# Re-pacing of the FFN weight-split pipeline: finer unit steps, new pool assignment, reordered evacuation in the seven-product multiply, and earlier or deeper prefetch of the embedding data

A Trainium2 kernel in Tile, reviewed for correctness before it was run.

## The reference

~~~python
import math
import jax, jax.numpy as jnp
from jax import lax
import numpy as np
D_MODEL = 1024
BATCH = 1
SEQ = 512
DEPTH = 1
PLE_DIM = 256
D_FF = 2816
MLA_HEADS = 8
MLA_NOPE = 64
MLA_ROPE = 32
MLA_QK = MLA_NOPE + MLA_ROPE
MLA_V = 64
MLA_Q_RANK = 256
MLA_KV_RANK = 128
ROPE_THETA = 10000.0
DIFF_HEADS = 4
DIFF_QK = 64
DIFF_V = 2 * DIFF_QK
MIX_WIDTH = MLA_HEADS * MLA_V + DIFF_HEADS * DIFF_V
IN_SIZES = (MLA_Q_RANK, MLA_KV_RANK, MLA_ROPE,
            DIFF_HEADS * 2 * DIFF_QK, DIFF_HEADS * 2 * DIFF_QK, DIFF_HEADS * DIFF_V)
N_IN = sum(IN_SIZES)
IN_OFFSETS = [int(v) for v in np.cumsum(IN_SIZES)[:-1]]
Q_BLOCK = 128
EPS = 1e-6
kernel_name = "hybrid_mla_diffattn_macaron_encoder"
def rms_norm(x, g):
    xf = x.astype(jnp.float32)
    y = xf * lax.rsqrt(jnp.mean(xf * xf, axis=-1, keepdims=True) + EPS)
    return (y * g.astype(jnp.float32)).astype(x.dtype)
def swiglu(u, w_gate, w_up, w_down):
    return (jax.nn.silu(u @ w_gate) * (u @ w_up)) @ w_down
def rope_tables(S, dtype):
    pos = jnp.arange(S, dtype=jnp.float32)
    inv = ROPE_THETA ** (-jnp.arange(0, MLA_ROPE, 2, dtype=jnp.float32) / MLA_ROPE)
    ang = pos[:, None] * inv[None, :]
    ang = jnp.concatenate([ang, ang], axis=-1)
    return jnp.cos(ang).astype(dtype), jnp.sin(ang).astype(dtype)
def apply_rope(x, cos, sin):
    half = x.shape[-1] // 2
    rot = jnp.concatenate([-x[..., half:], x[..., :half]], axis=-1)
    return x * cos + rot * sin
def sweep_query_blocks(block_fn, qs):
    B, H, S, _ = qs[0].shape
    nb = S // Q_BLOCK
    blocks = tuple(q.reshape(B, H, nb, Q_BLOCK, q.shape[-1]).transpose(2, 0, 1, 3, 4) for q in qs)
    starts = jnp.arange(nb, dtype=jnp.int32) * Q_BLOCK
    out = lax.map(lambda a: block_fn(a[0], *a[1]), (starts, blocks))
    dv = out.shape[-1]
    return out.transpose(1, 0, 3, 2, 4).reshape(B, S, H * dv)
def mla_mixer(q_lat, kv_lat, k_rope, g_q_lat, w_q_up, g_kv_lat, w_kv_up, g_q, g_k, cos, sin):
    B, S, _ = q_lat.shape
    q = (rms_norm(q_lat, g_q_lat) @ w_q_up).reshape(B, S, MLA_HEADS, MLA_QK)
    kv = (rms_norm(kv_lat, g_kv_lat) @ w_kv_up).reshape(B, S, MLA_HEADS, MLA_NOPE + MLA_V)
    k_nope, v = kv[..., :MLA_NOPE], kv[..., MLA_NOPE:]
    q_nope = rms_norm(q[..., :MLA_NOPE], g_q[:MLA_NOPE])
    q_rot = apply_rope(rms_norm(q[..., MLA_NOPE:], g_q[MLA_NOPE:]), cos[:, None, :], sin[:, None, :])
    k_nope = rms_norm(k_nope, g_k[:MLA_NOPE])
    k_rot = apply_rope(rms_norm(k_rope, g_k[MLA_NOPE:]), cos, sin)
    q = jnp.concatenate([q_nope, q_rot], axis=-1).transpose(0, 2, 1, 3)
    k = jnp.concatenate([k_nope, jnp.broadcast_to(k_rot[:, :, None, :], (B, S, MLA_HEADS, MLA_ROPE))],
                        axis=-1).transpose(0, 2, 1, 3)
    v = v.transpose(0, 2, 1, 3)
    scale = MLA_QK ** -0.5
    def block(start, qb):
        s = jnp.einsum('bhqd,bhkd->bhqk', qb, k).astype(jnp.float32) * scale
        a = jax.nn.softmax(s, axis=-1)
        return jnp.einsum('bhqk,bhkd->bhqd', a.astype(v.dtype), v)
    return sweep_query_blocks(block, (q,))
def diff_mixer(qd, kd, vd, g_q, g_k, lq1, lk1, lq2, lk2, g_sub, slopes, lambda_init):
    B, S, _ = qd.shape
    q = rms_norm(qd.reshape(B, S, DIFF_HEADS, 2, DIFF_QK), g_q)
    k = rms_norm(kd.reshape(B, S, DIFF_HEADS, 2, DIFF_QK), g_k)
    q1 = q[:, :, :, 0].transpose(0, 2, 1, 3)
    q2 = q[:, :, :, 1].transpose(0, 2, 1, 3)
    k1 = k[:, :, :, 0].transpose(0, 2, 1, 3)
    k2 = k[:, :, :, 1].transpose(0, 2, 1, 3)
    v = vd.reshape(B, S, DIFF_HEADS, DIFF_V).transpose(0, 2, 1, 3)
    lam = (jnp.exp(jnp.sum(lq1.astype(jnp.float32) * lk1.astype(jnp.float32)))
           - jnp.exp(jnp.sum(lq2.astype(jnp.float32) * lk2.astype(jnp.float32))) + lambda_init)
    scale = DIFF_QK ** -0.5
    pos_k = jnp.arange(S, dtype=jnp.int32)
    def block(start, q1b, q2b):
        pos_q = start + jnp.arange(Q_BLOCK, dtype=jnp.int32)
        dist = jnp.abs(pos_q[:, None] - pos_k[None, :]).astype(jnp.float32)
        bias = -slopes[:, None, None] * dist
        a1 = jax.nn.softmax(jnp.einsum('bhqd,bhkd->bhqk', q1b, k1).astype(jnp.float32) * scale + bias, axis=-1)
        a2 = jax.nn.softmax(jnp.einsum('bhqd,bhkd->bhqk', q2b, k2).astype(jnp.float32) * scale + bias, axis=-1)
        a = a1 - lam * a2
        return jnp.einsum('bhqk,bhkd->bhqd', a.astype(v.dtype), v)
    o = sweep_query_blocks(block, (q1, q2)).reshape(B, S, DIFF_HEADS, DIFF_V)
    o = rms_norm(o, g_sub) * (1.0 - lambda_init)
    return o.reshape(B, S, DIFF_HEADS * DIFF_V)
def setup_inputs(seed: int = 0) -> dict:
    key = jax.random.key(seed)
    ks = jax.random.split(key, 32)
    f32 = jnp.float32
    def w(k, shape, fan_in):
        return jax.random.normal(k, shape, f32) * (fan_in ** -0.5)
    def gain(k, n):
        return 1.0 + 0.02 * jax.random.normal(k, (DEPTH, n), f32)
    return {
        "x": jax.random.normal(ks[0], (BATCH, SEQ, D_MODEL), f32),
        "p": jax.random.normal(ks[1], (DEPTH, BATCH, SEQ, PLE_DIM), f32),
        "g_ffn1": gain(ks[2], D_MODEL),
        "w_ffn1_gate": w(ks[3], (DEPTH, D_MODEL, D_FF), D_MODEL),
        "w_ffn1_up": w(ks[4], (DEPTH, D_MODEL, D_FF), D_MODEL),
        "w_ffn1_down": w(ks[5], (DEPTH, D_FF, D_MODEL), D_FF),
        "g_mix": gain(ks[6], D_MODEL),
        "w_in": w(ks[7], (DEPTH, D_MODEL, N_IN), D_MODEL),
        "g_q_lat": gain(ks[8], MLA_Q_RANK),
        "w_q_up": w(ks[9], (DEPTH, MLA_Q_RANK, MLA_HEADS * MLA_QK), MLA_Q_RANK),
        "g_kv_lat": gain(ks[10], MLA_KV_RANK),
        "w_kv_up": w(ks[11], (DEPTH, MLA_KV_RANK, MLA_HEADS * (MLA_NOPE + MLA_V)), MLA_KV_RANK),
        "g_mla_q": gain(ks[12], MLA_QK),
        "g_mla_k": gain(ks[13], MLA_QK),
        "g_diff_q": gain(ks[14], DIFF_QK),
        "g_diff_k": gain(ks[15], DIFF_QK),
        "lambda_q1": 0.1 * jax.random.normal(ks[16], (DEPTH, DIFF_QK), f32),
        "lambda_k1": 0.1 * jax.random.normal(ks[17], (DEPTH, DIFF_QK), f32),
        "lambda_q2": 0.1 * jax.random.normal(ks[18], (DEPTH, DIFF_QK), f32),
        "lambda_k2": 0.1 * jax.random.normal(ks[19], (DEPTH, DIFF_QK), f32),
        "g_diff_sub": gain(ks[20], DIFF_V),
        "w_out": w(ks[21], (DEPTH, MIX_WIDTH, D_MODEL), MIX_WIDTH),
        "g_ffn2": gain(ks[22], D_MODEL),
        "w_ffn2_gate": w(ks[23], (DEPTH, D_MODEL, D_FF), D_MODEL),
        "w_ffn2_up": w(ks[24], (DEPTH, D_MODEL, D_FF), D_MODEL),
        "w_ffn2_down": w(ks[25], (DEPTH, D_FF, D_MODEL), D_FF),
        "g_ple_in": gain(ks[26], D_MODEL),
        "w_ple_gate": w(ks[27], (DEPTH, D_MODEL, D_MODEL), D_MODEL),
        "b_ple_gate": 0.02 * jax.random.normal(ks[28], (DEPTH, D_MODEL), f32),
        "w_ple_proj": w(ks[29], (DEPTH, PLE_DIM, D_MODEL), PLE_DIM),
        "g_ple_out": gain(ks[30], D_MODEL),
    }
def reference(x, p, g_ffn1, w_ffn1_gate, w_ffn1_up, w_ffn1_down, g_mix, w_in, g_q_lat, w_q_up,
              g_kv_lat, w_kv_up, g_mla_q, g_mla_k, g_diff_q, g_diff_k, lambda_q1, lambda_k1,
              lambda_q2, lambda_k2, g_diff_sub, w_out, g_ffn2, w_ffn2_gate, w_ffn2_up, w_ffn2_down,
              g_ple_in, w_ple_gate, b_ple_gate, w_ple_proj, g_ple_out):
    S = x.shape[1]
    cos, sin = rope_tables(S, x.dtype)
    slopes = 2.0 ** (-8.0 * jnp.arange(1, DIFF_HEADS + 1, dtype=jnp.float32) / DIFF_HEADS)
    h = x
    for i in range(DEPTH):
        lambda_init = 0.8 - 0.6 * math.exp(-0.3 * i)
        h = h + 0.5 * swiglu(rms_norm(h, g_ffn1[i]), w_ffn1_gate[i], w_ffn1_up[i], w_ffn1_down[i])
        u = rms_norm(h, g_mix[i]) @ w_in[i]
        q_lat, kv_lat, k_rope, qd, kd, vd = jnp.split(u, IN_OFFSETS, axis=-1)
        o_mla = mla_mixer(q_lat, kv_lat, k_rope, g_q_lat[i], w_q_up[i], g_kv_lat[i], w_kv_up[i],
                          g_mla_q[i], g_mla_k[i], cos, sin)
        o_diff = diff_mixer(qd, kd, vd, g_diff_q[i], g_diff_k[i], lambda_q1[i], lambda_k1[i],
                            lambda_q2[i], lambda_k2[i], g_diff_sub[i], slopes, lambda_init)
        h = h + jnp.concatenate([o_mla, o_diff], axis=-1) @ w_out[i]
        h = h + 0.5 * swiglu(rms_norm(h, g_ffn2[i]), w_ffn2_gate[i], w_ffn2_up[i], w_ffn2_down[i])
        gate = jax.nn.sigmoid(rms_norm(h, g_ple_in[i]) @ w_ple_gate[i] + b_ple_gate[i])
        h = h + gate * rms_norm(p[i] @ w_ple_proj[i], g_ple_out[i])
    return h
_drawn_inputs = setup_inputs
def setup_inputs(seed=0):
    import zlib
    import numpy as np
    out = dict(_drawn_inputs(seed))
    spreads = {}
    factors = {'g_ffn1': 5.897,
     'g_mix': 3.41,
     'g_q_lat': 8.0,
     'g_kv_lat': 8.0,
     'g_mla_q': 8.0,
     'g_mla_k': 8.0,
     'g_diff_q': 6.588,
     'g_diff_k': 6.814,
     'g_diff_sub': 51.224,
     'g_ffn2': 8.0,
     'g_ple_in': 64.0,
     'b_ple_gate': 64.0,
     'g_ple_out': 54.64}
    for name, (base, spread) in spreads.items():
        noise = np.random.default_rng([zlib.crc32(name.encode()), seed]).standard_normal(out[name].shape)
        drawn = base * np.exp(spread * noise) if base else spread * noise
        out[name] = __import__('jax').numpy.asarray(drawn.astype(out[name].dtype))
    for name, factor in factors.items():
        out[name] = (out[name] * factor).astype(out[name].dtype)
    return out
~~~

## The kernel before

This version passed the check below.

Parts that the change does not touch are left out, as marked.

~~~python
import math
from contextlib import ExitStack
import concourse.bass as bass
import concourse.tile as tile
from concourse import mybir
from concourse._compat import with_exitstack
F32 = mybir.dt.float32
F32R = mybir.dt.float32r
AF = mybir.ActivationFunctionType
ALU = mybir.AluOpType
AX = mybir.AxisListType
P = 128
S = 512
DM = 1024
KT = DM // P
TT = S // P
DFF = 2816
NF = DFF // P
FGROUPS = ((0, 4, True), (4, 6, False), (10, 6, False), (16, 6, False))
RAWS = 3
HS = S // 2
NH = 8
NOPE = 64
ROPE = 32
QK = NOPE + ROPE
DH = 4
EPS = 1e-6
LAMBDA_INIT = 0.8 - 0.6 * math.exp(-0.3 * 0)
BLK = 1024
FILL_PRE = "TTTTTTTTTTTTTKTKTKTTT"
FILL_MID = "TKK"
FILL_STEPS = ("T", "TT", "TT", "TT", "T", "") + ("E", "") * 8
HEADS = "DDMDMDMMMMMM"
GC = {"ffn1": 0, "mix": 8, "ffn2": 16, "ple_in": 24, "ple_out": 32, "b_ple": 40,
      "q_lat": 48, "kv_lat": 50, "sub": 51, "dq": 52, "dk": 53, "mq": 54, "mk": 55}
NGC = 56
CC = {"ident": 0, "dist": 128, "cos": 1024, "sin": 1152, "ones": 1280, "invn": 1281, "epsq": 1284}
NCC = 1286
@with_exitstack
def encoder_layer(ctx, tc, xT, pT, wst, gcols, rows, consts, out):
    nc = tc.nc
    MM = nc.tensor.matmul
    const = ctx.enter_context(tc.tile_pool(name="const", bufs=1))
    sm = ctx.enter_context(tc.tile_pool(name="sm", bufs=4))
    nrm = ctx.enter_context(tc.tile_pool(name="nrm", bufs=1))
    rawp = ctx.enter_context(tc.tile_pool(name="rawp", bufs=RAWS))
    hlp = ctx.enter_context(tc.tile_pool(name="hlp", bufs=3))
    pgp = ctx.enter_context(tc.tile_pool(name="pgp", bufs=27))
    ET = mybir.EngineType
    ctx.enter_context(tc.manual_schedule(engines={ET.PE}))
    IN_ORDER = {ET.PE, ET.DVE, ET.Activation, ET.Pool}
    psp = ctx.enter_context(tc.tile_pool(name="psp", bufs=8, space=bass.MemoryType.PSUM))
    drp = ctx.enter_context(tc.tile_pool(name="drp", bufs=1, space=bass.MemoryType.DRAM))
    scope = {}
    def open_scope(**bufs):
        scope["stack"] = ExitStack()
        for k, n in bufs.items():
            scope[k] = scope["stack"].enter_context(tc.tile_pool(name=k, bufs=n, reuse_waits="tile"))
    def close_scope():
        scope["stack"].close()
    def t2(name, dt=F32):
        return scope["t2p"].tile([P, S], dt, tag="t2", name=name)
    def page(name, shape=(P, 2, S), dt=F32R, pool=None):
        return (pool or pgp).tile(list(shape), dt, tag="pg", name=name)
    def psum(name):
        return psp.tile([P, S], F32, tag="ps", name=name)
    UP = (768, 768, BLK)
    st = {"off": P * sum(UP), "raws": 0, "time": 0.0}
    def split(dst_h, dst_l, src):
        nc.scalar.copy(dst_h, src)
        nc.vector.tensor_sub(dst_l, src, dst_h.bitcast(F32))
    def sub(dst_l, src, dst_h):
        nc.vector.tensor_sub(dst_l, src, dst_h.bitcast(F32))
    def take(n):
        src = wst[st["off"]:st["off"] + P * n].rearrange("(p c) -> p c", p=P)
        st["off"] += P * n
        return src
    def raw_tile(name="raw"):
        return rawp.tile([P, BLK], F32, tag="raw", name=name)
    def hl_tile(which, name="hl", dt=F32R):
        return (hlp if which == 0 else scope["hlq"]).tile([P, 2, BLK], dt, tag="hl", name=name)
    held = [0, 0]
    class Chunk:
        def __init__(self, n, which=0):
            self.n, self.which = n, which
            self.loads = [self.load]
            self.steps = [(0.1, self.cast, 1), (1.2 * n / BLK, self.low, 0)]
        def load(self):
            self.raw = raw_tile()
            nc.sync.dma_start(out=self.raw[:, :self.n], in_=take(self.n))
        def cast(self):
            self.hl = hl_tile(self.which)
            nc.scalar.copy(self.hl[:, 0, :self.n], self.raw[:, :self.n])
        def low(self):
            c = slice(0, self.n)
            sub(self.hl[:, 1, c], self.raw[:, c], self.hl[:, 0, c])
            st["raws"] -= 1
            self.out = self.hl
        def release(self):
            held[self.which] -= 1
    class Unit:
        LO, HI = slice(0, S), slice(S, BLK)
        def __init__(self, which):
            self.which = which
            self.loads = [self.load_b, self.load_a]
            self.steps = [(0.0, self.sums, 0), (0.0, self.cast_a, 1), (1.2, self.cast_b, 1), (1.2, self.low_b, 0),
                          (0.0, self.cast_c, 0), (0.7, self.low_c, 0), (0.0, self.cast_s, 1), (1.2, self.low_s, 0)]
        def load_b(self):
            self.s0, self.s1 = take(BLK), take(BLK)
            self.rb, self.rc = raw_tile("rb"), t2("rc")
            nc.sync.dma_start(out=self.rb, in_=self.s1)
            nc.sync.dma_start(out=self.rc, in_=self.s0[:, self.LO])
        def load_a(self):
            self.ra = raw_tile("ra")
            nc.sync.dma_start(out=self.ra, in_=self.s0)
        def sums(self):
            nc.gpsimd.dma_start(out=self.rb[:, self.LO], in_=self.s1[:, self.HI], accum_op=ALU.add)
            nc.gpsimd.dma_start(out=self.rc, in_=self.s1[:, self.LO], accum_op=ALU.add)
        def cast_a(self):
            self.xa = hl_tile(self.which, "xa")
            nc.scalar.copy(self.xa[:, 0, :], self.ra)
        def cast_b(self):
            self.xb = hl_tile(self.which, "xb")
            nc.scalar.copy(self.xb[:, 0, :], self.rb)
            sub(self.xa[:, 1, :], self.ra, self.xa[:, 0, :])
        def low_b(self):
            ra, LO, HI = self.ra, self.LO, self.HI
            sub(self.xb[:, 1, :], self.rb, self.xb[:, 0, :])
            nc.gpsimd.tensor_add(ra[:, LO], ra[:, LO], self.rb[:, LO])
            nc.gpsimd.tensor_add(ra[:, HI], ra[:, HI], ra[:, LO])
            st["raws"] -= 1
        def cast_c(self):
            self.xc = page("xc")
            nc.scalar.copy(self.xc[:, 0, :], self.rc)
        def low_c(self):
            sub(self.xc[:, 1, :], self.rc, self.xc[:, 0, :])
        def cast_s(self):
            self.xs = hl_tile(self.which, "xs")
            nc.scalar.copy(self.xs[:, 0, :], self.ra)
        def low_s(self):
            sub(self.xs[:, 1, :], self.ra, self.xs[:, 0, :])
            st["raws"] -= 1
            xa, xb, xc, xs = self.xa, self.xb, self.xc, self.xs
            self.out = [(xa, 0), (xa, S), (xb, 0), (xb, S), (xc, 0), (xs, 0), (xs, S)]
        def release(self):
            held[self.which] -= 3
    items = []
    def ffn_items():
        for f0, n, plain in FGROUPS:
            if plain:
                items.extend(Chunk(BLK) for _ in range(2 * n))
            else:
                items.extend(Unit(u % 2) for u in range(n))
            items.extend(Chunk(n * P, 0 if m < KT // 2 else 1) for m in range(KT))
    ffn_items()
    items.extend(Chunk(2 * 416) for _ in range(4))
    items.extend(Chunk(BLK) for _ in range(12))
    items.extend(Chunk(BLK) for _ in range(2))
    items.extend(Chunk(BLK) for _ in range(8))
    ffn_items()
    items.extend(Chunk(BLK) for _ in range(KT))
    loads = [ld for it in items for ld in it.loads]
    loads.reverse()
    items.reverse()
    ready, used = [], []
    def load_ahead():
        while loads and st["raws"] < RAWS:
            st["raws"] += 1
            loads.pop()()
    def advance():
        if not items:
            return False
        it = items[-1]
        cost, fn, tiles = it.steps[0]
        if held[it.which] + tiles > 3:
            return False
        held[it.which] += tiles
        it.steps.pop(0)
        fn()
        st["time"] -= cost
        if not it.steps:
            ready.append(items.pop())
        load_ahead()
        return True
    def slot(us, ahead=3):
        st["time"] = min(st["time"] + us, 1.5)
        load_ahead()
        while st["time"] > 0 and len(ready) < ahead and advance():
            pass
    def nxt(ahead=0):
        if used:
            used.pop().release()
        load_ahead()
        while not ready:
            assert advance()
        it = ready.pop(0)
        used.append(it)
        while len(ready) < ahead and advance():
            pass
        return it.out
# ... lines 201 to 205 left out
    cst = const.tile([P, NCC], F32, name="cst")
    gc = const.tile([P, NGC], F32, name="gc")
    def pairs(name):
# ... lines 209 to 213 left out
        return out_
    zero = t2("zero")
    nc.vector.memset(zero[:, :P], 0.0)
    pw = psum("pw")
    for _ in range(10):
        MM(pw[:, :P], lhsT=zero[:, :P], rhs=zero[:, :P], start=True, stop=True)
    warm = const.tile([P, 1], F32, name="warm")
# ... lines 221 to 223 left out
    row = const.tile([P, 320], F32, name="row")
    ident = cst[:, CC["ident"]:CC["ident"] + P]
    ones = cst[:, CC["ones"]:CC["ones"] + 1]
    mhalf = const.tile([P, 64], F32, name="mhalf")
    nc.gpsimd.memset(mhalf, -0.5)
    def g(name, t=0):
        return gc[:, GC[name] + t:GC[name] + t + 1]
    def rsqrt(dst, src):
# ... lines 232 to 234 left out
        m = mhalf[:, :n]
        if len(src.shape) == 3:
            m = m.rearrange("p (a b) -> p a b", b=src.shape[2])
        nc.gpsimd.tensor_tensor(out=dst, in0=src, in1=m, op=ALU.pow)
    def rsqrt_act(dst, src):
        nc.scalar.activation(dst, src, AF.Sqrt)
        nc.vector.reciprocal(dst, dst)
        t = sm.tile(list(src.shape), F32, tag="nwt", name="nwt", bufs=2)
# ... lines 243 to 245 left out
        nc.vector.tensor_mul(dst, dst, t)
    def square_sum(acc, src, first, eng=None):
        if first:
            nc.scalar.activation(acc, src, AF.Square)
        else:
            sq = t2("sq")
            nc.scalar.activation(sq, src, AF.Square)
            (eng or nc.gpsimd).tensor_add(acc, acc, sq)
    def bcast_cols(ps, r4):
        for j in range(TT):
            nc.tensor.transpose(out=ps[:, j * P:(j + 1) * P],
                                in_=r4[:, j:j + 1].broadcast_to([P, P]), identity=ident)
    def col_rsqrt(acc, n, cs=None):
# ... lines 259 to 261 left out
        v4 = sm.tile([P, TT], F32, tag="v4", name="v4")
        if cs is None:
            nc.vector.tensor_scalar(v4, ps[:, :TT], 1.0 / n, EPS, op0=ALU.mult, op1=ALU.add)
        else:
            nc.vector.scalar_tensor_tensor(out=v4, in0=ps[:, :TT], scalar=1.0 / n, in1=cs,
                                           op0=ALU.mult, op1=ALU.mult)
            nc.vector.tensor_mul(v4, v4, cs)
            nc.vector.tensor_scalar_add(v4, v4, EPS)
        r4 = sm.tile([P, TT], F32, tag="r4", name="r4")
        rsqrt(r4, v4)
        if cs is not None:
            nc.gpsimd.tensor_mul(r4, r4, cs)
        return r4
    def row_bcast(r4, rbc=None):
        ps = psum("ps_bc")
        bcast_cols(ps, r4)
        if rbc is None:
            rbc = nrm.tile([P, S], F32, tag="rbc", name="rbc")
        nc.scalar.copy(rbc, ps)
        return rbc
    class Norm:
        def __init__(self, name, eng=None):
# ... lines 284 to 286 left out
            self.acc = nrm.tile([P, S], F32, tag="acc", name="acc")
# ... lines 288 to 296 left out
        def square(self, t):
            square_sum(self.acc, h[t], t == 0, self.eng)
    def mm3(ps, wh, wl, ah, al, start, stop, **kw):
        MM(ps, lhsT=wh, rhs=ah, start=start, stop=False, **kw)
        MM(ps, lhsT=wh, rhs=al, start=False, stop=False, **kw)
        MM(ps, lhsT=wl, rhs=ah, start=False, stop=stop, **kw)
    def proj(ps, w, acts, col0=0):
        n = len(acts)
        for k in range(n):
            c = slice((col0 + k) * P, (col0 + k + 1) * P)
            mm3(ps, w[:, 0, c], w[:, 1, c], acts[k][:, 0, :], acts[k][:, 1, :], k == 0, k == n - 1)
    n1 = Norm("ffn1")
    pe_dram = drp.tile([KT, P, S], F32, name="pe_dram")
    rpe = const.tile([P, TT], F32, name="rpe")
    first = []
    for _ in range(2):
        it = items.pop()
        loads.pop()
        it.raw, it.hl, it.src = raw_tile(), hl_tile(0), take(BLK)
        held[0] += 1
        first.append(it)
    def piece(it, a, b):
        nc.scalar.copy(it.hl[:, 0, a:b], it.raw[:, a:b])
        sub(it.hl[:, 1, a:b], it.raw[:, a:b], it.hl[:, 0, a:b])
    half = [(0, S), (S, BLK)]
    nc.scalar.dma_start(out=first[0].raw[:, :S], in_=first[0].src[:, :S])
    nc.scalar.activation(warm, warm, AF.Silu)
    nc.sync.dma_start(out=h[0], in_=xT[0])
    nc.sync.dma_start(out=first[1].raw[:, :S], in_=first[1].src[:, :S])
    for t in range(1, 4):
        nc.sync.dma_start(out=h[t], in_=xT[t])
    for it in first:
        nc.sync.dma_start(out=it.raw[:, S:], in_=it.src[:, S:])
    for t in range(4, KT):
        nc.sync.dma_start(out=h[t], in_=xT[t])
    st["raws"] = 2
    load_ahead()
    piece(first[0], 0, S)
    n1.add(0, False)
# ... lines 336 to 338 left out
    for it in first:
        piece(it, S, BLK)
    st["raws"] = 0
    for t in range(4, KT):
        n1.add(t, False)
    load_ahead()
    nc.sync.dma_start(out=cst, in_=consts)
    nc.sync.dma_start(out=row, in_=rows.partition_broadcast(P))
    early = [psum("ps_g"), psum("ps_u")]
    for k in range(KT):
        c = slice(k * P, (k + 1) * P)
        for ps, it in zip(early, first):
            mm3(ps, it.hl[:, 0, c], it.hl[:, 1, c], n1.act[k][:, 0, :], n1.act[k][:, 1, :], k == 0, k == KT - 1)
    while len(ready) < 1:
        advance()
    for t in range(KT):
        n1.square(t)
        if t == 3:
            slot(3.0)
    held[0] -= 2
    def pe_norm():
        pe_acc = t2("pe_acc")
        for m in range(KT):
            pe = t2("pel")
            nc.gpsimd.dma_start(out=pe, in_=pe_dram[m])
            square_sum(pe_acc, pe, m == 0)
            yield
        r4 = col_rsqrt(pe_acc, DM)
        nc.vector.tensor_copy(out=rpe, in_=r4)
        yield
    class Forms:
        N1, T2, N3, N4 = range(4)
        B11, B21, B22 = (0, 0), (4, 0), (4, HS)
        def __init__(self, name, rbc):
            self.name, self.rbc = name, rbc
            self.sa = [None] * KT
            self.pg = [[None] * 4 for _ in range(2)]
        def build(self, kp):
            def v(t):
                return t.rearrange("p (a b) -> p a b", b=HS)
            def put(i, src):
                pg_ = page(f"fm{i}")
                d = pg_.rearrange("p x (a b) -> p x a b", b=HS)
                split(d[:, 0], d[:, 1], src)
                self.pg[kp][i] = pg_
            y = hl_tile(1, "y", F32)
            ks = (2 * kp, 2 * kp + 1, 2 * kp + 4, 2 * kp + 5)
            for i, k in enumerate(ks):
                nc.vector.scalar_tensor_tensor(out=y[:, i // 2, (i % 2) * S:(i % 2 + 1) * S], in0=h[k],
                                               scalar=g(self.name, k), in1=self.rbc, op0=ALU.mult, op1=ALU.mult)
                yield
            q = [y[:, i].rearrange("p (a b) -> p a b", b=S) for i in range(2)]
            b11, b12 = q[0][:, :, :HS], q[0][:, :, HS:]
            b21, b22 = q[1][:, :, :HS], q[1][:, :, HS:]
            n1, t2_, n3, n4 = [v(t2(f"f{i}")) for i in range(4)]
            nc.gpsimd.tensor_sub(n1, b11, b12)
            nc.gpsimd.tensor_sub(n3, b12, b22)
            for i, k in enumerate(ks):
                self.sa[k] = page(f"sa{k}")
                split(self.sa[k][:, 0, :], self.sa[k][:, 1, :], y[:, i // 2, (i % 2) * S:(i % 2 + 1) * S])
                yield
            nc.vector.tensor_add(t2_, b22, n1)
            put(self.N1, n1)
            yield
            nc.vector.tensor_sub(n4, b21, t2_)
            put(self.T2, t2_)
            yield
            put(self.N3, n3)
            yield
            put(self.N4, n4)
            yield
        def at(self, i, k):
            if isinstance(i, tuple):
                c = slice(i[1], i[1] + HS)
                pg_ = self.sa[i[0] + k]
            else:
                c = slice((k % 2) * HS, (k % 2 + 1) * HS)
                pg_ = self.pg[k // 2][i]
            return pg_[:, 0, c], pg_[:, 1, c]
    MUL = 12 * 0.12
    def seven(forms, after=None):
        F_ = Forms
        A11, A12, S1, A22, S3, S2, S4 = nxt()
        r1, r2, r3 = psum("r1"), psum("r2"), psum("r3")
        q1, q2, q3 = t2("q1"), t2("q2"), t2("q3")
        lo, hi = slice(0, HS), slice(HS, S)
        def mul(r, left, i, start):
            x, c0 = left
            for k in range(4):
                c = slice(c0 + k * P, c0 + (k + 1) * P)
                bh, bl = forms.at(i, k)
                mm3(r[:, lo], x[:, 0, c], x[:, 1, c], bh, bl, start and k == 0, k == 3, skip_group_check=True)
        mul(r2, S2, F_.T2, True)
        slot(MUL)
        mul(r1, A11, F_.B11, True)
        nc.scalar.copy(q1[:, lo], r1[:, lo])
        nc.vector.tensor_sub(q1[:, hi], q1[:, lo], r2[:, lo])
        slot(MUL - 0.42)
        mul(r3, S1, F_.N1, True)
        nc.vector.tensor_add(q2[:, lo], r3[:, lo], q1[:, lo])
        slot(MUL - 0.42)
        mul(r2, S3, F_.N3, False)
        nc.vector.tensor_sub(q3[:, hi], r2[:, lo], q2[:, lo])
        slot(MUL - 0.42)
        mul(r1, A12, F_.B21, False)
        after(0, r1[:, lo])
        mul(r3, S4, F_.B22, False)
        nc.vector.tensor_add(q2[:, hi], r3[:, lo], q1[:, hi])
        after(1, q2[:, hi])
        mul(r2, A22, F_.N4, False)
        nc.vector.tensor_sub(q3[:, lo], r2[:, lo], q1[:, lo])
        after(2, q3)
    def ffn(norm, after, side=None, early=None):
        st_ = {}
        def put_ht(v, hts):
            ht = page("ht")
            split(ht[:, 0, :], ht[:, 1, :], v)
            hts.append(ht)
        def evac(psg, psu, hts):
            rbc = st_["rbc"]
            a = t2("a")
            nc.vector.tensor_mul(a, psg, rbc)
            nc.scalar.activation(a, a, AF.Silu)
            v = t2("v")
            nc.vector.tensor_mul(v, psu, rbc)
            nc.vector.tensor_mul(v, a, v)
            put_ht(v, hts)
        def pair(hts):
            a0 = t2("a0")
            box = {}
            def gate(i, c):
                if i < 2:
                    nc.scalar.activation(a0[:, i * HS:(i + 1) * HS], c, AF.Silu)
                    slot(MUL - 0.42 * i)
                else:
                    nc.scalar.activation(c, c, AF.Silu)
                    box["a1"] = c
                    slot(MUL - 0.42)
            def up(i, c):
                if i < 2:
                    nc.vector.tensor_mul(a0[:, i * HS:(i + 1) * HS], c, a0[:, i * HS:(i + 1) * HS])
                    slot(MUL - 0.42 * (i + 1))
                else:
                    nc.vector.tensor_mul(c, c, box["a1"])
                    put_ht(a0, hts)
                    put_ht(c, hts)
                    slot(MUL - 2.5)
            seven(forms, gate)
            seven(forms, up)
        forms = builder = None
        def build(n):
            for _ in range(n):
                if builder is not None:
                    next(builder, None)
        for gi, (f0, n, plain) in enumerate(FGROUPS):
            hts = []
            if plain:
                late = []
                for f in range(n):
                    if f == 0 and early is not None:
                        psg, psu = early
                    else:
                        psg = psum("ps_g")
                        proj(psg, nxt(), norm.act)
                        slot(5.4)
                        if f == 1:
                            st_["r4"] = col_rsqrt(norm.acc, DM)
                        build(2)
                        psu = psum("ps_u")
                        proj(psu, nxt(), norm.act)
                        slot(3.5)
                    late.append((psg, psu, hts))
                    if f == 1:
# ... lines 512 to 514 left out
                    if f > 0:
# ... lines 516 to 518 left out
                        build(3)
            else:
                build(99)
                for f in range(0, n, 2):
                    pair(hts)
            for m in range(KT):
                ps = psum("ps_d")
                proj(ps, nxt(), hts)
                nc.vector.scalar_tensor_tensor(out=h[m], in0=ps, scalar=0.5, in1=h[m],
                                               op0=ALU.mult, op1=ALU.add)
                last = gi == len(FGROUPS) - 1
                if last:
                    after(m)
                elif side is not None and gi > 0:
                    next(side, None)
                slot(0.68 * n - (1.5 if last else 0.75))
                build(2)
    nmix = Norm("mix")
    h_dram = drp.tile([KT, P, S], F32, name="h_dram")
    def after1(m):
        nmix.add(m)
        nc.scalar.dma_start(out=h_dram[m], in_=h[m])
    ffn(n1, after1, early=early)
    in_order.close()
# ... lines 543 to 553 left out
    def in_cols(ncol, evac):
        pss = [psum("ps_in") for tt in range(TT)]
        for kk in range(KT // 2):
            w = chunk()
            for tt in range(TT):
# ... lines 559 to 567 left out
                tick()
                yield 1.3
    lraw, lraw_pg = [], []
    segs = ((0, 256), (256, 384), (384, 416))
    lss = sm.tile([P, TT, 3], F32, tag="lss", name="lss", bufs=1)
    lr = sm.tile([P, TT, 3], F32, tag="lr", name="lr", bufs=1)
    invn = cst[:, CC["invn"]:CC["invn"] + 3]
    def evac_c0(tt, ps):
# ... lines 576 to 579 left out
        lraw.append(lr_)
        junk = t2("junk")
        nc.scalar.activation(junk[:, :416], lr_[:, :416], AF.Square)
        for i, (a, b) in enumerate(segs):
# ... lines 584 to 588 left out
    gcm = const.tile([P, 4], F32, name="gcm")
# ... lines 590 to 593 left out
    nc.vector.tensor_scalar_mul(gcm[:, 2:3], g("dq"), -64 ** -0.5)
    nc.vector.tensor_scalar_mul(gcm[:, 3:4], g("sub"), 1.0 - LAMBDA_INIT)
    trig = const.tile([P, 4, TT, ROPE], F32, name="trig")
    HR = ROPE // 2
    nc.vector.tensor_scalar_mul(row[:, :ROPE], row[:, :ROPE], 2.0 ** -0.5)
    for i in range(2):
        def gr(lo, hi):
            return row[:, i * ROPE + lo:i * ROPE + hi].unsqueeze(1).broadcast_to([P, TT, hi - lo])
        cosv = cst[:, CC["cos"]:CC["cos"] + TT * ROPE].rearrange("p (t r) -> p t r", r=ROPE)
        sinv = cst[:, CC["sin"]:CC["sin"] + TT * ROPE].rearrange("p (t r) -> p t r", r=ROPE)
        nc.gpsimd.tensor_mul(trig[:, 2 * i], cosv, gr(0, ROPE))
        nc.gpsimd.tensor_mul(trig[:, 2 * i + 1, :, :HR], sinv[:, :, :HR], gr(HR, ROPE))
        nc.gpsimd.tensor_mul(trig[:, 2 * i + 1, :, HR:], sinv[:, :, HR:], gr(0, HR))
    lam = const.tile([P, 4], F32, name="lam")
    lt = const.tile([P, 64], F32, name="lt")
# ... lines 609 to 615 left out
    def scale_rows(dst, src, col):
        nc.gpsimd.tensor_scalar(dst, src, col, 1.0, op0=ALU.mult, op1=ALU.mult)
    qnat, knat, vm = [], [], []
    kTs = []
    def rope(dst, src, ti, tt, nh):
        tmp = sm.tile([P, NH, ROPE], F32, tag="rtmp", name="rtmp", bufs=1)
        def tb(i, lo, hi):
            return trig[:, i, tt, lo:hi].unsqueeze(1).broadcast_to([P, nh, hi - lo])
        nc.vector.tensor_mul(tmp[:, :nh, :HR], src[:, :, HR:], tb(2 * ti + 1, 0, HR))
        nc.vector.tensor_mul(tmp[:, :nh, HR:], src[:, :, :HR], tb(2 * ti + 1, HR, ROPE))
# ... lines 626 to 628 left out
    def prep():
        up, off = [], 0
        for i, n in enumerate(UP):
            raw = raw_tile("upraw")
            nc.sync.dma_start(out=raw[:, :n], in_=wst[off:off + P * n].rearrange("(p c) -> p c", p=P))
            off += P * n
            uh, ul = page(f"uph{i}", (P, BLK), pool=scope["pgx"]), page(f"upl{i}", (P, BLK))
            split(uh[:, :n], ul[:, :n], raw[:, :n])
            up.append((uh, ul))
        yield 8
        latT = [page(f"latT{i}") for i in range(3)]
        for i in (0, 1, 2):
            ps = psum(f"lat{i}")
            c = slice(i * P, (i + 1) * P)
            for tt in range(TT):
                nc.vector.tensor_scalar_mul(lraw[tt][:, c], lraw[tt][:, c], lr[:, tt, i // 2:i // 2 + 1])
                nc.tensor.transpose(out=ps[:, tt * P:(tt + 1) * P], in_=lraw[tt][:, c], identity=ident)
            split_scaled(latT[i][:, 0, :], latT[i][:, 1, :], ps, g("q_lat", i) if i < 2 else g("kv_lat"))
        kr = sm.tile([P, TT, ROPE], F32, tag="kr", name="kr", bufs=1)
        krr = sm.tile([P, TT, ROPE], F32, tag="krr", name="krr", bufs=1)
        for tt in range(TT):
            nc.vector.tensor_scalar_mul(kr[:, tt, :], lraw[tt][:, 384:416], lr[:, tt, 2:3])
            rope(krr[:, tt:tt + 1, :], kr[:, tt:tt + 1, :], 1, tt, 1)
        yield 3
        for tt in range(TT):
            tk = slice(tt * P, (tt + 1) * P)
            qn = page(f"qnat{tt}", (P, NH, QK), F32)
            qs = sm.tile([P, NH, 2], F32, tag="qs", name="qs")
            for i in range(2):
# ... lines 658 to 663 left out
                q3 = qn[:, hs, :]
                nc.scalar.copy(q3, ps[:, :384].rearrange("p (h d) -> p h d", d=QK))
                sq = t2("sqq")
                s3 = sq[:, :384].rearrange("p (h d) -> p h d", d=QK)
                nc.scalar.activation(s3, q3, AF.Square, scale=0.125)
# ... lines 669 to 672 left out
            qr = sm.tile([P, NH, 2], F32, tag="qr", name="qr")
            rsqrt_act(qr, qs)
            qnat.append(qn)
            def norm_q(qn=qn, qr=qr, tt=tt):
                qro = sm.tile([P, NH, ROPE], F32, tag="qro", name="qro", bufs=1)
# ... lines 678 to 680 left out
            later(3, norm_q)
            yield 3
        mla["latk"], mla["up"], mla["krr"] = latT[2], up[2], krr
    def prep_kv():
        lk, (uh, ul), krr = mla["latk"], mla["up"], mla["krr"]
        for tt in range(TT):
# ... lines 687 to 693 left out
            kn = kpg[:, tt % 2, :]
            nc.scalar.copy(kn, kv[0])
            sq = t2("sqk")
            nc.scalar.activation(sq, kn, AF.Square, scale=0.125)
            ks = sm.tile([P, NH], F32, tag="ks", name="ks")
            nc.vector.tensor_reduce(out=ks, in_=sq.rearrange("p (h d) -> p h d", d=NOPE), op=ALU.add, axis=AX.X)
            nc.vector.tensor_scalar_add(ks, ks, EPS)
            kq = sm.tile([P, NH], F32, tag="kq", name="kq")
            (rsqrt if tt == TT - 1 else rsqrt_act)(kq, ks)
            kn3 = kn.rearrange("p (h d) -> p h d", d=NOPE)
            knat.append(kn)
# ... lines 705 to 708 left out
            vps = kv[1].rearrange("p (h d) -> p h d", d=NOPE)
            nc.scalar.copy(vt[:, :, 0, :], vps)
            nc.vector.tensor_sub(vt[:, :, 1, :], vps, vt[:, :, 0, :].bitcast(F32))
            vm.append(vt)
            tick()
            yield 1.3
        ps = psum("ps_kr")
        for tt in range(TT):
            nc.tensor.transpose(out=ps[:ROPE, tt * P:(tt + 1) * P], in_=krr[:, tt, :], identity=ident)
        kTs.extend(page(f"kT{i}") for i in range(4))
        k0 = kTs[0]
        split(k0[NOPE:QK, 0, :], k0[NOPE:QK, 1, :], ps[:ROPE, :])
        for kT in kTs[1:]:
            nc.gpsimd.dma_start(out=kT[NOPE:QK], in_=k0[NOPE:QK])
        yield 0.4
    dnat = [[], []]
    dss = [sm.tile([P, TT, 8], F32, tag=f"dss{i}", name=f"dss{i}", bufs=1) for i in range(2)]
    vd, vd_pg = [], []
    def evac_qk(which, pages, tt, ps):
        dn = pages[tt // 2][:, tt % 2, :]
        nc.scalar.activation(dn, ps, AF.Copy, scale=r4[:, tt:tt + 1])
        sq = t2("sqd")
        nc.scalar.activation(sq, dn, AF.Square, scale=0.125)
        ds_ = dss[which]
# ... lines 733 to 735 left out
        if tt == TT - 1:
            nc.vector.tensor_scalar_add(ds_, ds_, EPS)
            dr = sm.tile([P, TT, 8], F32, tag="dr", name="dr", bufs=2)
# ... lines 739 to 750 left out
    def cols():
        for which in range(2):
            pages = [page(f"dn{which}{j}", dt=F32) for j in range(2)]
            yield from in_cols(S, lambda tt, ps: evac_qk(which, pages, tt, ps))
        yield from in_cols(S, evac_v)
    for ci, _ in enumerate(in_cols(416, evac_c0)):
        if ci == 5:
            r4 = col_rsqrt(nmix.acc, DM)
    def embed():
        pa = []
        for k in range(2):
            pt_ = t2("pT")
            nc.sync.dma_start(out=pt_, in_=pT[k])
            ah, al = t2("pTh", F32R), t2("pTl", F32R)
            split(ah, al, pt_)
            pa.append((ah, al))
        for m in range(KT):
            if m % 4 == 0:
                w = chunk()
            ps = psum("ps_pe")
            for k in range(2):
                c = slice(((m % 4) * 2 + k) * P, ((m % 4) * 2 + k + 1) * P)
                mm3(ps, w[:, 0, c], w[:, 1, c], pa[k][0], pa[k][1], k == 0, k == 1)
            pe = t2("pe")
            nc.vector.tensor_copy(out=pe, in_=ps)
            nc.gpsimd.dma_start(out=pe_dram[m], in_=pe)
            yield
    side = cols()
    emb = embed()
    for n in prep():
        for _ in range(n):
            next(side)
    kvs = prep_kv()
    work = {"T": side, "K": kvs, "E": emb}
    def run(seq):
        for c in seq:
            next(work[c], None)
    run(FILL_PRE)
    oT, oD = [None] * 4, [None] * 4
    opair = {}
    dist = cst[:, CC["dist"]:CC["dist"] + 896]
    class Mla:
        def __init__(self, hd):
            self.hd = hd
        def a(self):
# ... lines 796 to 812 left out
            self.sums = sm.tile([P, TT], F32, tag="sums", name="sums")
            self.nmx = sm.tile([P, TT], F32, tag="nmx", name="nmx")
        def b(self, qt):
# ... lines 816 to 818 left out
            nc.vector.tensor_reduce(out=self.nmx[:, qt:qt + 1], in_=ps, op=ALU.max, axis=AX.X, negate=True)
            pr = t2("pr")
            nc.scalar.activation(pr, ps, AF.Exp, bias=self.nmx[:, qt:qt + 1], accum_out=self.sums[:, qt:qt + 1])
            rs = sm.tile([P, 1], F32, tag="rs", name="rs")
            nc.vector.reciprocal(rs, self.sums[:, qt:qt + 1])
            scale_rows(pr, pr, rs)
            self.prs.append(pr)
# ... lines 826 to 832 left out
        def d(self):
            half, pr = self.hd % 2, self.hd // 2
            if half == 0:
                opair[pr] = t2("opair")
            oc = opair[pr]
            lo = t2("olo")
            nc.scalar.copy(lo[:64, :], self.po[64:, :])
            nc.vector.tensor_add(oc[64 * half:64 * half + 64, :], self.po[:64, :], lo[:64, :])
            if half:
                oT[pr] = page(f"oT{pr}")
                if pr < 3:
                    nc.gpsimd.tensor_copy(out=oT[pr][:, 0, :], in_=oc)
                    nc.gpsimd.tensor_sub(oT[pr][:, 1, :], oc, oT[pr][:, 0, :].bitcast(F32))
                else:
                    split(oT[pr][:, 0, :], oT[pr][:, 1, :], oc)
        def d1(self):
# ... lines 849 to 851 left out
    class Diff:
        def __init__(self, hd):
            self.hd = hd
        def a(self):
            hd = self.hd
            self.bias = page("bias", (P, 896), F32)
            nc.gpsimd.tensor_scalar(self.bias, dist, 2.0 ** (-8.0 * (hd + 1) / DH), 1.0,
                                    op0=ALU.mult, op1=ALU.mult)
            qk = []
# ... lines 861 to 870 left out
            self.sums = sm.tile([P, TT, 2], F32, tag="dsum", name="dsum", bufs=5)
        def b(self, qt):
            tk = slice(qt * P, (qt + 1) * P)
            w0 = 384 - 128 * qt
            pp = []
            sums = self.sums[:, qt, :]
            mx = sm.tile([P, 2], F32, tag="dmx", name="dmx")
            pds = [psum("ps_ds0"), psum("ps_ds1")]
# ... lines 879 to 883 left out
            for mp in range(2):
                pr = t2("dpr")
                nc.vector.tensor_tensor_reduce(out=pr, in0=pds[mp], in1=self.bias[:, w0:w0 + S], op0=ALU.add,
                                               op1=ALU.min, scale=1.0, scalar=3.0e38, accum_out=mx[:, mp:mp + 1])
                pp.append(pr)
            for mp in range(2):
                nc.scalar.activation(pp[mp], pp[mp], AF.Exp, bias=mx[:, mp:mp + 1], scale=-1.0, accum_out=sums[:, mp:mp + 1])
            if self.hd == 0 and qt == 0:
                nc.scalar.activation(lam[:, 0:2], lam[:, 0:2], AF.Exp)
                nc.vector.tensor_sub(lam[:, 2:3], lam[:, 1:2], lam[:, 0:1])
                nc.vector.tensor_scalar_add(lam[:, 3:4], lam[:, 2:3], -LAMBDA_INIT)
            rs = sm.tile([P, 1], F32, tag="drs", name="drs")
            nc.vector.reciprocal(rs, sums[:, 1:2])
            nc.vector.tensor_scalar(rs, rs, lam[:, 3:4], sums[:, 0:1], op0=ALU.mult, op1=ALU.mult)
            if qt < TT - 1:
                scale_rows(pp[1], pp[1], rs)
                nc.gpsimd.tensor_add(pp[0], pp[0], pp[1])
            else:
                nc.vector.scalar_tensor_tensor(out=pp[0], in0=pp[1], scalar=rs, in1=pp[0],
                                               op0=ALU.mult, op1=ALU.add)
# ... lines 904 to 910 left out
        def d(self):
            ou = t2("ou")
            nc.scalar.copy(ou, self.po)
            sq = t2("sqo")
            nc.scalar.activation(sq, ou, AF.Square)
            self.ou, self.sq = ou, sq
        def d1(self):
            cs = sm.tile([P, TT], F32, tag="dcs", name="dcs")
            nc.vector.reciprocal(cs, self.sums[:, :, 0])
            self.ro = col_rsqrt(self.sq, P, cs)
        def d2(self):
# ... lines 922 to 963 left out
    NU = len(units)
# ... lines 965 to 1120 left out
_INS = ["xT", "pT", "wst", "gcols", "rows", "consts"]
_OUTS = [((KT, P, S), "float32")]
def kernel(**inputs):
# ... lines 1124 to 1131 left out
    for name in _INS:
        a = packed[name]
        arrays[f"in_{name}_dram"] = a
        args.append(nc.dram_tensor(f"in_{name}_dram", a.shape, _mybir.dt.from_np(a.dtype), kind="ExternalInput").ap())
    for i, (shape, dtype) in enumerate(_OUTS):
        dt = _mybir.dt.from_np(_np.dtype(dtype))
        args.append(nc.dram_tensor(f"out_{i}_dram", shape, dt, kind="ExternalOutput").ap())
# ... lines 1139 to 1144 left out
~~~

## The change

The change spreads preparation of each Strassen-style weight unit evenly over the seven products of the preceding unit. It does this with eleven small steps and a fixed `steps(n)` count in place of a running time budget. Units and down-projection chunks swap pools, and the `y` staging tile now counts against its pool. Inside `seven`, the first product is copied out by ScalarE at once, which shortens the wait before its bank accumulates again. The embedding load is issued earlier, and the embedding norm prefetches two tiles ahead on the sync queue.

~~~diff
--- before.py
+++ after.py
@@ -28,9 +28,9 @@
 LAMBDA_INIT = 0.8 - 0.6 * math.exp(-0.3 * 0)
 BLK = 1024
 FILL_PRE = "TTTTTTTTTTTTTKTKTKTTT"
 FILL_MID = "TKK"
-FILL_STEPS = ("T", "TT", "TT", "TT", "T", "") + ("E", "") * 8
+FILL_STEPS = ("T", "TTE", "TT", "TT", "T", "") + ("E", "") * 8
 HEADS = "DDMDMDMMMMMM"
 GC = {"ffn1": 0, "mix": 8, "ffn2": 16, "ple_in": 24, "ple_out": 32, "b_ple": 40,
       "q_lat": 48, "kv_lat": 50, "sub": 51, "dq": 52, "dk": 53, "mq": 54, "mk": 55}
 NGC = 56
@@ -102,10 +102,12 @@
         LO, HI = slice(0, S), slice(S, BLK)
         def __init__(self, which):
             self.which = which
             self.loads = [self.load_b, self.load_a]
-            self.steps = [(0.0, self.sums, 0), (0.0, self.cast_a, 1), (1.2, self.cast_b, 1), (1.2, self.low_b, 0),
-                          (0.0, self.cast_c, 0), (0.7, self.low_c, 0), (0.0, self.cast_s, 1), (1.2, self.low_s, 0)]
+            self.steps = [(0.0, self.sums, 0), (0.1, self.cast_a, 1), (0.1, self.cast_b, 1), (1.2, self.low_a, 0),
+                          (1.2, self.low_b, 0), (0.1, self.cast_c, 0), (0.7, self.low_c, 0),
+                          (0.1, self.cast_s0, 1), (0.7, self.low_s0, 0), (0.1, self.cast_s1, 0),
+                          (0.7, self.low_s1, 0)]
         def load_b(self):
             self.s0, self.s1 = take(BLK), take(BLK)
             self.rb, self.rc = raw_tile("rb"), t2("rc")
             nc.sync.dma_start(out=self.rb, in_=self.s1)
@@ -121,8 +123,9 @@
             nc.scalar.copy(self.xa[:, 0, :], self.ra)
         def cast_b(self):
             self.xb = hl_tile(self.which, "xb")
             nc.scalar.copy(self.xb[:, 0, :], self.rb)
+        def low_a(self):
             sub(self.xa[:, 1, :], self.ra, self.xa[:, 0, :])
         def low_b(self):
             ra, LO, HI = self.ra, self.LO, self.HI
             sub(self.xb[:, 1, :], self.rb, self.xb[:, 0, :])
@@ -133,13 +136,17 @@
             self.xc = page("xc")
             nc.scalar.copy(self.xc[:, 0, :], self.rc)
         def low_c(self):
             sub(self.xc[:, 1, :], self.rc, self.xc[:, 0, :])
-        def cast_s(self):
+        def cast_s0(self):
             self.xs = hl_tile(self.which, "xs")
-            nc.scalar.copy(self.xs[:, 0, :], self.ra)
-        def low_s(self):
-            sub(self.xs[:, 1, :], self.ra, self.xs[:, 0, :])
+            nc.scalar.copy(self.xs[:, 0, self.LO], self.ra[:, self.LO])
+        def low_s0(self):
+            sub(self.xs[:, 1, self.LO], self.ra[:, self.LO], self.xs[:, 0, self.LO])
+        def cast_s1(self):
+            nc.scalar.copy(self.xs[:, 0, self.HI], self.ra[:, self.HI])
+        def low_s1(self):
+            sub(self.xs[:, 1, self.HI], self.ra[:, self.HI], self.xs[:, 0, self.HI])
             st["raws"] -= 1
             xa, xb, xc, xs = self.xa, self.xb, self.xc, self.xs
             self.out = [(xa, 0), (xa, S), (xb, 0), (xb, S), (xc, 0), (xs, 0), (xs, S)]
         def release(self):
@@ -149,10 +156,10 @@
         for f0, n, plain in FGROUPS:
             if plain:
                 items.extend(Chunk(BLK) for _ in range(2 * n))
             else:
-                items.extend(Unit(u % 2) for u in range(n))
-            items.extend(Chunk(n * P, 0 if m < KT // 2 else 1) for m in range(KT))
+                items.extend(Unit(1 - u % 2) for u in range(n))
+            items.extend(Chunk(n * P, 1 if m < KT // 2 and not plain else 0) for m in range(KT))
     ffn_items()
     items.extend(Chunk(2 * 416) for _ in range(4))
     items.extend(Chunk(BLK) for _ in range(12))
     items.extend(Chunk(BLK) for _ in range(2))
@@ -181,13 +188,17 @@
         if not it.steps:
             ready.append(items.pop())
         load_ahead()
         return True
-    def slot(us, ahead=3):
-        st["time"] = min(st["time"] + us, 1.5)
+    def slot(us):
+        st["time"] = us
         load_ahead()
-        while st["time"] > 0 and len(ready) < ahead and advance():
+        while st["time"] > 0 and advance():
             pass
+    def steps(n):
+        load_ahead()
+        for _ in range(n):
+            advance()
     def nxt(ahead=0):
         if used:
             used.pop().release()
         load_ahead()
@@ -353,16 +364,19 @@
         advance()
     for t in range(KT):
         n1.square(t)
         if t == 3:
-            slot(3.0)
+            steps(2)
     held[0] -= 2
     def pe_norm():
         pe_acc = t2("pe_acc")
-        for m in range(KT):
-            pe = t2("pel")
-            nc.gpsimd.dma_start(out=pe, in_=pe_dram[m])
-            square_sum(pe_acc, pe, m == 0)
+        pes = []
+        for m in range(KT + 2):
+            if m < KT:
+                pes.append(t2("pel"))
+                nc.sync.dma_start(out=pes[m], in_=pe_dram[m])
+            if m >= 2:
+                square_sum(pe_acc, pes[m - 2], m == 2)
             yield
         r4 = col_rsqrt(pe_acc, DM)
         nc.vector.tensor_copy(out=rpe, in_=r4)
         yield
@@ -380,8 +394,9 @@
                 pg_ = page(f"fm{i}")
                 d = pg_.rearrange("p x (a b) -> p x a b", b=HS)
                 split(d[:, 0], d[:, 1], src)
                 self.pg[kp][i] = pg_
+            held[1] += 1
             y = hl_tile(1, "y", F32)
             ks = (2 * kp, 2 * kp + 1, 2 * kp + 4, 2 * kp + 5)
             for i, k in enumerate(ks):
                 nc.vector.scalar_tensor_tensor(out=y[:, i // 2, (i % 2) * S:(i % 2 + 1) * S], in0=h[k],
@@ -405,8 +420,9 @@
             yield
             put(self.N3, n3)
             yield
             put(self.N4, n4)
+            held[1] -= 1
             yield
         def at(self, i, k):
             if isinstance(i, tuple):
                 c = slice(i[1], i[1] + HS)
@@ -414,9 +430,8 @@
             else:
                 c = slice((k % 2) * HS, (k % 2 + 1) * HS)
                 pg_ = self.pg[k // 2][i]
             return pg_[:, 0, c], pg_[:, 1, c]
-    MUL = 12 * 0.12
     def seven(forms, after=None):
         F_ = Forms
         A11, A12, S1, A22, S3, S2, S4 = nxt()
         r1, r2, r3 = psum("r1"), psum("r2"), psum("r3")
@@ -428,27 +443,31 @@
                 c = slice(c0 + k * P, c0 + (k + 1) * P)
                 bh, bl = forms.at(i, k)
                 mm3(r[:, lo], x[:, 0, c], x[:, 1, c], bh, bl, start and k == 0, k == 3, skip_group_check=True)
         mul(r2, S2, F_.T2, True)
-        slot(MUL)
+        nc.scalar.copy(q2[:, hi], r2[:, lo])
+        steps(1)
         mul(r1, A11, F_.B11, True)
         nc.scalar.copy(q1[:, lo], r1[:, lo])
-        nc.vector.tensor_sub(q1[:, hi], q1[:, lo], r2[:, lo])
-        slot(MUL - 0.42)
+        steps(2)
         mul(r3, S1, F_.N1, True)
         nc.vector.tensor_add(q2[:, lo], r3[:, lo], q1[:, lo])
-        slot(MUL - 0.42)
+        steps(2)
         mul(r2, S3, F_.N3, False)
         nc.vector.tensor_sub(q3[:, hi], r2[:, lo], q2[:, lo])
-        slot(MUL - 0.42)
+        nc.vector.tensor_sub(q1[:, hi], q1[:, lo], q2[:, hi])
+        steps(1)
         mul(r1, A12, F_.B21, False)
         after(0, r1[:, lo])
+        steps(1)
         mul(r3, S4, F_.B22, False)
         nc.vector.tensor_add(q2[:, hi], r3[:, lo], q1[:, hi])
         after(1, q2[:, hi])
+        steps(2)
         mul(r2, A22, F_.N4, False)
         nc.vector.tensor_sub(q3[:, lo], r2[:, lo], q1[:, lo])
         after(2, q3)
+        steps(2)
     def ffn(norm, after, side=None, early=None):
         st_ = {}
         def put_ht(v, hts):
             ht = page("ht")
@@ -468,22 +487,18 @@
             box = {}
             def gate(i, c):
                 if i < 2:
                     nc.scalar.activation(a0[:, i * HS:(i + 1) * HS], c, AF.Silu)
-                    slot(MUL - 0.42 * i)
                 else:
                     nc.scalar.activation(c, c, AF.Silu)
                     box["a1"] = c
-                    slot(MUL - 0.42)
             def up(i, c):
                 if i < 2:
                     nc.vector.tensor_mul(a0[:, i * HS:(i + 1) * HS], c, a0[:, i * HS:(i + 1) * HS])
-                    slot(MUL - 0.42 * (i + 1))
                 else:
                     nc.vector.tensor_mul(c, c, box["a1"])
                     put_ht(a0, hts)
                     put_ht(c, hts)
-                    slot(MUL - 2.5)
             seven(forms, gate)
             seven(forms, up)
         forms = builder = None
         def build(n):
@@ -528,10 +543,11 @@
                                                op0=ALU.mult, op1=ALU.add)
                 last = gi == len(FGROUPS) - 1
                 if last:
                     after(m)
-                elif side is not None and gi > 0:
-                    next(side, None)
+                elif side is not None and gi == 1:
+                    for _ in range(2):
+                        next(side, None)
                 slot(0.68 * n - (1.5 if last else 0.75))
                 build(2)
     nmix = Norm("mix")
     h_dram = drp.tile([KT, P, S], F32, name="h_dram")
@@ -763,8 +779,9 @@
             nc.sync.dma_start(out=pt_, in_=pT[k])
             ah, al = t2("pTh", F32R), t2("pTl", F32R)
             split(ah, al, pt_)
             pa.append((ah, al))
+        yield
         for m in range(KT):
             if m % 4 == 0:
                 w = chunk()
             ps = psum("ps_pe")
~~~

## The check

The check is the build for the chip, then a run in the instruction-level simulator with its race detector on. The run must end, and the outputs must be finite and agree with the reference within bounds. The ways it can end:

A. it passes
B. a data race: two accesses to the same memory (SBUF, PSUM or DRAM) that nothing orders, a PSUM bank conflict among them
C. a semaphore race: a wait that different increments can meet, or an increment or clear that is not ordered with a wait and can change what the wait sees
D. deadlock or hang: instructions wait on each other for ever, whether the build finds the cycle, the simulator stops, or the run times out
E. NaN or inf turns up in an output or on the way
F. wrong values: finite, but they differ from the reference by more than the check allows
G. a read of memory that was never written or still holds another tile's data, or an access out of bounds
H. the build refuses the kernel: no space, an operand or instruction that the hardware rules do not allow, or a check of the builder such as low-precision accumulation
I. the chip stops the program with an error

## The review, before the run

The main risk is deadlock. In the FFN phases the compute engines appear to run in code order, so a tile's first write on one of them must not need a slot that only later code on the same engine frees.

**`hl` slots.** `advance` refuses a step when `held[it.which] + tiles > 3`.
- A unit takes 1+1+1 on its pool (`cast_a`, `cast_b`, `cast_s0`) and `release` returns 3. The later half steps take 0.
- Units alternate pools 1,0,1,0,1,0, so unit u+1 fills the pool that u-1 freed at `nxt()`.
- `seven` offers 1+2+2+1+1+2+2 = 11 steps, and a unit has 11.
- After unit 5 (pool 0), the first three down chunks fill pool 1. The fourth waits until m=1 releases the first. Chunks 4 to 7 then use pool 0.
- When `ready` is empty, every earlier item in that pool has been consumed. `assert advance()` can then fail only because of `y`.

**`y` accounting.** `held[1] += 1` has no check in front of it.
- Group 0 now uses pool 0 only, so `held[1]` is 0 when the first `y` starts.
- The builder yields 12 per `kp`, 24 in all. The visible calls give 3+5+5 = 13 in the f loop and then two per m, so it ends at m=5.
- Pool 0 holds chunks m, m+1 and m+2, so unit 0 cannot start before m=5. It then reaches `y`+`xa`+`xb` = 3.
- `cast_s0` comes after the decrement. `build(99)` also stands before the first `pair`.

**Raw tiles.** `low_b` and `low_s1` each give one back, after the last reads of `rb` and `ra`. The next unit's `load_b` and `load_a` have run before its `sums` and `cast_a`. At most two `rc` tiles live at once.

**`t2` slots.**
- The peak in a pair is `a0`, the gate's `q3`, the up pass's `q1`, `q2`, `q3` and two `rc`, which is 7, as before.
- The old side work kept `pe_acc` alive through group 2's pairs, making 8.
- The new side work needs `pe_acc`, three `pel`, `sq` and at most two `rc`, which is 7, inside group 1's down loop only.
- It needs 11 `next` calls and gets 16, so `rpe` is written.

**Pages.** 16 forms, 6 `ht`, one `xc` and the four pages of `h` make 27 of 27.

**Values in `seven`.**
- `q2[:, hi]` takes S2·T2 before `mul(r2, S3, F_.N3, False)` accumulates. `q1[:, hi] = q1[:, lo] - q2[:, hi]` reads it before `q2[:, hi]` is overwritten, both on VectorE. The result equals the old one.
- `start` flags are unchanged and r1, r2 and r3 are separate PSUM tiles. The skill's PSUM page says a matmul without the first flag adds where an earlier matmul set the bits, and engine reads do not alter them.
- The ScalarE read of `r2` between two PE writes is a tracked dependency on the same tile.

**Reuse order of `q2` and `xs`.** ScalarE now writes `q2` first. VectorE's write to `q2[:, lo]` needs `q1[:, lo]`, a later ScalarE result, so it is ordered behind. Each `xs` half has its high part written before the VectorE subtraction that reads it.

**`ra` in place.** `low_a` precedes `low_b`, so the GpSimd additions come after both reads of the original `ra`. `cast_s0` and `cast_s1` read the summed halves.

**`pe_dram`.** GpSimd DMAs write it and sync now reads it. The skill's DMA page says a queue gives no write-to-read order, so the same-queue form gave no protection either. The DRAM tile's tracked dependency orders both versions.

**Embedding.** `embed` yields 9 times and `FILL_STEPS` has 9 E. The chunk calls stay at the old steps, so weight order holds. `pes[m - 2]` ends at index 7.

**Startup.** `steps(2)` at t == 3 meets `held[0]` = 3 and does nothing. The old `slot(3.0)` did the same.

**Least trust.** The four `pTh`/`pTl` tiles now live from fill step 1 instead of step 6, in an attention-phase `t2` pool whose size is not shown. The same four were already live beside later Diff and Mla heads, so a new peak is unlikely. Left-out code could also still call `slot` with `ahead`, use `MUL`, or rebind `steps`. Nothing shown does.

Chances: A 86%, B 2%, C 1%, D 5%, E 0.5%, F 1.5%, G 1%, H 2.5%, I 0.5%.

Forecast: A.

## The result

The version passed the check.

## An earlier try

An earlier version of this change deadlocked:

~~~text
DeadlockException: Deadlock detected!
Tile q3_8191 (needed by I-8257, InstTensorTensor from kernel.py::456) is waiting for a slot of tag 't2' of pool 't2p' (bufs=10); all of that tag's slots are held by a0_8076, pe_acc_7833, pel_8019, pel_8058, q1_8189, q2_8190, q3_8082, rc_7996, rc_8070, rc_8240.
Tile rb_8239 (needed by I-8241, InstDMACopy from kernel.py::113) is waiting for a slot of tag 'raw' of pool 'rawp' (bufs=3); all of that tag's slots are held by ra_8032, ra_8127, rb_8069.
If the tiles on a line above must be live at the same time, raise bufs= for their tag or give some of them another tag.
  line 1155, in kernel: with _tile.TileContext(nc) as tc:
~~~

From that version to this one:

~~~diff
--- before.py
+++ after.py
@@ -538,20 +538,21 @@
                     pair(hts)
             for m in range(KT):
                 ps = psum("ps_d")
                 proj(ps, nxt(), hts)
                 nc.vector.scalar_tensor_tensor(out=h[m], in0=ps, scalar=0.5, in1=h[m],
                                                op0=ALU.mult, op1=ALU.add)
                 last = gi == len(FGROUPS) - 1
                 if last:
                     after(m)
-                elif side is not None and gi > 0:
-                    next(side, None)
+                elif side is not None and gi == 1:
+                    for _ in range(2):
+                        next(side, None)
                 slot(0.68 * n - (1.5 if last else 0.75))
                 build(2)
     nmix = Norm("mix")
     h_dram = drp.tile([KT, P, S], F32, name="h_dram")
     def after1(m):
         nmix.add(m)
         nc.scalar.dma_start(out=h_dram[m], in_=h[m])
     ffn(n1, after1, early=early)
     in_order.close()
~~~

## Which parts matter

Each of these was run through the same check:

- the change without its part at lines 357 to 409 (from `slot(3.0)`) of the kernel before: passed the check

## Why

**The `t2` slots decide it.** The earlier try differed from this version in one place only: the rule for when `ffn` calls `next(side, None)`. It made one call per m in every group with `gi > 0` except the last. The generator needs 11 calls: ten loop yields plus the final one. After group 1's eight calls it had loaded `pes[0]` to `pes[7]` and summed only `pes[0]` to `pes[5]`. So `pe_acc` and two `pel` tiles stayed live into group 2's first pair.

The tool message gives the sum:
- three side tiles;
- `a0` and the gate pass's `q3_8082`, which hold the gate values;
- the up pass's `q1` and `q2`;
- three `rc`.

That fills all ten slots, and `q3_8191` is the eleventh. In code order the waiter is `nc.vector.tensor_sub(q3[:, hi], r2[:, lo], q2[:, lo])` in the up pass. Each holder took its slot earlier but has its last reader later. `a0` and `q3_8082` are read in the rest of the up pass, each `rc` by a `low_c` not yet emitted, and the side tiles in group 2's down loop. VectorE appears to run in code order here, so it cannot reach a `low_c` that would free a slot. `rb_8239` comes before the waiter in code. It waits for a raw slot whose holders also have later readers.

The passing version writes `elif side is not None and gi == 1:` with two calls per m. The 11th call falls at m=5, so no side tile reaches group 2's pairs. The pair's peak is then 8 of 10. The down loop needs `pe_acc`, three `pel`, `sq` and up to two `rc`, which is 7.

**The part run.** The change without the region from `slot(3.0)` to the end of the `y` accounting also passed. So `steps(2)` at startup, the deeper prefetch on the sync queue and `held[1] += 1` are not needed for a pass. They are harmless in the full version.

**Pool gate.** `if held[it.which] + tiles > 3` stops any step that takes a tile until the pool has room. Units alternate pools through `Unit(1 - u % 2)`, so the next unit fills the pool that the previous one left at `nxt()`. Giving neighbouring units the same pool would hold the next unit at `cast_a` until `nxt()` releases the current one, so its preparation would bunch up there and not be spread over the products. That is not run.

**Values.** `nc.scalar.copy(q2[:, hi], r2[:, lo])` saves S2·T2 before `mul(r2, S3, F_.N3, False)` adds to the bank. `q1[:, hi]` is formed from it before `nc.vector.tensor_add(q2[:, hi], ...)` overwrites it. Moving that subtraction below `after(1, ...)` would make that add read `q1[:, hi]` before anything has written it; not run. The Trainium skill's PSUM page allows a synchronised read of a partial sum in mid-group, and says engine accesses leave the accumulate bits alone.

**Halved sums.** `low_a` still comes before the in-place GpSimd additions in `low_b`, and both `xs` halves are cast after them. Of the two `xs` halves, `low_s1` alone counts `ra` back, after its last read. Counting it back in `low_s0` would emit the next load while `ra` still has reads to come; not run.

**`pe_dram`.** A GpSimd DMA writes it and a sync DMA now reads it. The DRAM tile's tracked dependency orders the two. The run with the sync read passed, and so did the part run, which keeps the old GpSimd read.

**Not settled.** Why loads run far enough ahead for three live `rc` is inferred. `st["raws"] = 0` after a further `load_ahead()` would leave the count one low, but lines 336 to 338 are left out. The attention-phase `t2` size is not shown, and the moved `E` step was not run apart from the rest.

## On a chip

The pass says nothing of whether the new pacing shortens the kernel on a chip; nothing shown measures that. The `pe_dram` read on the sync queue is safe there if it waits for the writing DMA's full completion count, since the Trainium skill's DMA page says queue placement does not order a read behind a write; that wait rests on Tile's tracking.

## The review in hindsight

The forecast was right. The deciding step was the lifetime comparison under `t2`: "The new side work needs `pe_acc`, three `pel`, `sq` and at most two `rc`, which is 7, inside group 1's down loop only." Where the side work runs is exactly what separates the passing version from the deadlocked try.

There is a real flaw in the count: "At most two `rc` tiles live at once." The tool message shows three. The review took `RAWS` at face value and did not follow the bookkeeping at startup, where `st["raws"] = 2`, `load_ahead()` and then `st["raws"] = 0` suggest one load more than the count admits. With three, the pair's peak is 8, and by the same reading the old side work made 9 of 10, so the margin was thinner than stated.

"Least trust" went to the attention phase's `t2` pool, where four tiles are held for longer. The FFN pair's `t2` use is where the earlier try ran out of slots.

## What to carry to other kernels

When a prefetch is deepened inside a generator that runs beside other work, list the tiles still live at its last yield before each later section, and add them to that section's own peak. Here one accumulator and two prefetched tiles carried over a group boundary made 11 tiles for 10 slots. Finishing the side work before the boundary cured it without more buffers. Take the number of outstanding loads from the counter's real history, resets included, and not from its limit.
